# A change to a kernel

A Trainium2 kernel in raw Bass for eight cores. Each change is traced through the code before it is run; then its result is given, and at the end why.

## The inputs

From the reference program:

~~~python
D_MODEL = 1024
BATCH = 8
SEQ = 2048
DEPTH = 2
DEC_BATCH = 128
DEC_SEQ = 1
PAST_LEN = 16384
PAGE_SIZE = 128
N_EVEN = (DEPTH + 1) // 2
N_ODD = DEPTH // 2
D_POOL = D_MODEL // 2
POOL_WINDOWS = (2, 4, 8, 16)
N_POOL_GROUPS = len(POOL_WINDOWS)
POOL_GROUP = D_POOL // N_POOL_GROUPS
POOL_HIST = max(POOL_WINDOWS) - 1
D_CONV = D_MODEL // 2
CONV_WIDTH = 3
CONV_HIST = CONV_WIDTH - 1
D_IN_EVEN = D_POOL + 3 * D_CONV
D_MIX_EVEN = D_POOL + D_CONV
D_GATE = D_MODEL
CHUNK = 128
N_SG_HEADS = 8
SG_HEAD = D_GATE // N_SG_HEADS
D_FF = -(-8 * D_MODEL // (3 * 256)) * 256
EPS = 1e-6
kernel_name = "hybrid_pool_shortconv_chunkgmlp_decode_step"
def setup_inputs(seed: int = 0) -> dict:
    key = jax.random.key(seed)
    ks = jax.random.split(key, 24)
    nrm = lambda k, shape, s: jax.random.normal(k, shape, jnp.float32) * s
    return {
        "x_prompt": nrm(ks[0], (BATCH, SEQ, D_MODEL), 1.0),
        "x_sample": nrm(ks[1], (DEC_BATCH, DEC_SEQ, D_MODEL), 1.0),
        "state_pool": nrm(ks[2], (N_EVEN, DEC_BATCH, POOL_HIST, D_POOL), 1.0),
        "state_conv": nrm(ks[3], (N_EVEN, DEC_BATCH, CONV_HIST, D_CONV), 1.0),
        "norm_mix": 1.0 + nrm(ks[4], (DEPTH, D_MODEL), 0.05),
        "norm_ffn": 1.0 + nrm(ks[5], (DEPTH, D_MODEL), 0.05),
        "norm_final": 1.0 + nrm(ks[6], (D_MODEL,), 0.05),
        "w_in_even": nrm(ks[7], (N_EVEN, D_MODEL, D_IN_EVEN), D_MODEL ** -0.5),
        "w_pool": nrm(ks[8], (N_EVEN, N_POOL_GROUPS, POOL_GROUP, POOL_GROUP), POOL_GROUP ** -0.5),
        "pool_scale": 1.0 + nrm(ks[9], (N_EVEN, D_POOL), 0.1),
        "conv_w": nrm(ks[10], (N_EVEN, CONV_WIDTH, D_CONV), CONV_WIDTH ** -0.5),
        "w_out_even": nrm(ks[11], (N_EVEN, D_MIX_EVEN, D_MODEL), D_MIX_EVEN ** -0.5),
        "w_in_odd": nrm(ks[12], (N_ODD, D_MODEL, 2 * D_GATE), D_MODEL ** -0.5),
        "norm_sg": 1.0 + nrm(ks[13], (N_ODD, D_GATE), 0.05),
        "w_s": nrm(ks[14], (N_ODD, N_SG_HEADS, CHUNK, CHUNK), CHUNK ** -0.5),
        "b_s": 1.0 + nrm(ks[15], (N_ODD, N_SG_HEADS, CHUNK), 0.1),
        "w_out_odd": nrm(ks[16], (N_ODD, D_GATE, D_MODEL), D_GATE ** -0.5),
        "ffn_w_gate": nrm(ks[17], (DEPTH, D_MODEL, D_FF), D_MODEL ** -0.5),
        "ffn_w_up": nrm(ks[18], (DEPTH, D_MODEL, D_FF), D_MODEL ** -0.5),
        "ffn_w_down": nrm(ks[19], (DEPTH, D_FF, D_MODEL), D_FF ** -0.5),
    }
~~~

## The kernel

This version passes the check below.

~~~python
import contextlib
import numpy as np
import concourse.bass as bass
import concourse.mybir as mybir
from concourse.bass_utils import run_bass_kernel_spmd
F32 = mybir.dt.float32
BF16 = mybir.dt.bfloat16
ALU = mybir.AluOpType
AF = mybir.ActivationFunctionType
AX = mybir.AxisListType
ENGS = ("pe", "act", "dve", "pool", "sp")
NCORES = 8
D = 1024
KC = 8
SEQ = 2048
NS = 16
T = SEQ + NS
DFF = 2816
NJ = DFF // 128
EPS = 1e-6
WINS = (2, 4, 8, 16)
WSLOT = 4096
NWSLOT = 3
def cut(widths):
    out, c = [], 0
    for w_ in widths:
        out.append((c, w_))
        c += w_
    assert c == T
    return out
TA = cut([256] * 7 + [272])
TB = cut([512, 512, 512, 256, 272])
TS = TB[3:] + TB[:3]
GROUPS = ((8, 8, 6), (6, 8, 8))
class Mem:
    def __init__(self, nbytes):
        self.segs = [[0, nbytes, None, {}]]
    def _split(self, at):
        for i, s in enumerate(self.segs):
            if s[0] < at < s[1]:
                self.segs.insert(i + 1, [at, s[1], s[2], dict(s[3])])
                s[1] = at
                return
    def over(self, lo, hi):
        self._split(lo)
        self._split(hi)
        return [s for s in self.segs if s[0] < hi and s[1] > lo]
    def write(self, lo, hi, ev):
        self.over(lo, hi)
        i = next(n for n, s in enumerate(self.segs) if s[0] >= lo)
        j = i
        while j < len(self.segs) and self.segs[j][1] <= hi:
            j += 1
        self.segs[i:j] = [[lo, hi, ev, {}]]
class V:
    __slots__ = ("m", "ap", "lo", "hi", "es", "more", "n3")
    def __init__(self, m, ap, lo, hi, es, more=(), n3=0):
        self.m, self.ap, self.lo, self.hi, self.es = m, ap, lo, hi, es
        self.more, self.n3 = more, n3
    def regs(self):
        return ((self.lo, self.hi),) + self.more
    def over(self):
        return [s for lo, hi in self.regs() for s in self.m.over(lo, hi)]
    def cut3(self, n):
        return V(self.m, self.ap.rearrange("p (n t) -> p n t", n=n), self.lo, self.hi, self.es, (), n)
    def __getitem__(self, key):
        a, b = key.start, key.stop
        if self.es == 0:
            return V(self.m, self.ap[:, a:b], self.lo, self.hi, 0)
        return V(self.m, self.ap[:, a:b], self.lo + a * self.es, self.lo + b * self.es, self.es)
class Sched:
    def __init__(self, nc, stack):
        self.nc = nc
        self.stack = stack
        self.ops = {e: [] for e in ENGS}
        self.sems = {}
        self.cnt = {}
        self.seen = {e: {} for e in ENGS}
        for e in ENGS:
            self._sem(e)
    def _sem(self, key):
        if key not in self.sems:
            self.sems[key] = self.stack.enter_context(self.nc.semaphore("s_" + str(key)))
            self.cnt[key] = 0
        return self.sems[key]
    def _waits(self, eng, reads, writes, extra=()):
        deps = {}
        def add(k, v):
            if deps.get(k, 0) < v:
                deps[k] = v
        for b in reads:
            for s in b.over():
                if s[2] is not None:
                    add(*s[2])
        for b in writes:
            for s in b.over():
                if s[2] is not None:
                    add(*s[2])
                for k, v in s[3].items():
                    add(k, v)
        for k, v in extra:
            add(k, v)
        waits = []
        seen = self.seen[eng]
        for k, v in deps.items():
            if k == eng and eng == "pe":
                continue
            if seen.get(k, 0) < v:
                seen[k] = v
                waits.append((k, v))
        return waits
    def _record(self, ev, reads, writes):
        k, v = ev
        for b in reads:
            for s in b.over():
                if s[3].get(k, 0) < v:
                    s[3][k] = v
        for b in writes:
            for lo, hi in b.regs():
                b.m.write(lo, hi, ev)
    def op(self, eng, fn, reads=(), writes=(), extra=()):
        waits = self._waits(eng, reads, writes, extra)
        self.cnt[eng] += 1
        ev = (eng, self.cnt[eng])
        sems = self.sems
        def emit(E, waits=waits, fn=fn, sem=sems[eng]):
            for k, v in waits:
                E.wait_ge(sems[k], v)
            ins = fn(E)
            ins.then_inc(sem, 1)
        self.ops[eng].append(emit)
        self._record(ev, reads, writes)
        return ev
    def dma(self, eng, out, in_, reads=(), writes=(), sem="dma", extra=()):
        waits = self._waits(eng, reads, writes, extra)
        s = self._sem(sem)
        self.cnt[sem] += 16
        ev = (sem, self.cnt[sem])
        sems = self.sems
        def emit(E, waits=waits, s=s):
            for k, v in waits:
                E.wait_ge(sems[k], v)
            E.dma_start(out=out, in_=in_).then_inc(s, 16)
        self.ops[eng].append(emit)
        self._record(ev, reads, writes)
        return ev
    def wait(self, eng, events):
        waits = self._waits(eng, (), (), extra=events)
        sems = self.sems
        def emit(E, waits=waits):
            for k, v in waits:
                E.wait_ge(sems[k], v)
        self.ops[eng].append(emit)
    def emit_all(self):
        nc = self.nc
        with nc.Block() as block:
            @block.tensor
            def _(E):
                for f in self.ops["pe"]:
                    f(E)
            @block.scalar
            def _(E):
                for f in self.ops["act"]:
                    f(E)
            @block.vector
            def _(E):
                for f in self.ops["dve"]:
                    f(E)
            @block.gpsimd
            def _(E):
                for f in self.ops["pool"]:
                    f(E)
            @block.sync
            def _(E):
                for f in self.ops["sp"]:
                    f(E)
def ffn_groups(l):
    gs, j = [], 0
    for n in GROUPS[l]:
        gs.append(list(range(j, j + n)))
        j += n
    assert j == NJ
    return gs
def dn_parts(chunks):
    h = (len(chunks) + 1) // 2
    return [chunks[:h], chunks[h:]]
def weight_plan():
    plan = []
    for g in range(4):
        plan.append((f"in0_p{g}", KC * 128))
    for j in range(4):
        plan.append((f"in0_conv{j}", KC * 384))
    for h in range(2):
        plan.append((f"out0_{h}", KC * 512))
    def ffn(l):
        for g, chunks in enumerate(ffn_groups(l)):
            for jj in sorted(set(j // 2 for j in chunks)):
                plan.append((f"gu{l}_{jj}", 2 * KC * 256))
            for i, part in enumerate(dn_parts(chunks)):
                plan.append((f"dn{l}_{g}_{i}", len(part) * 1024))
    ffn(0)
    for h in range(2):
        plan.append((f"v_{h}", KC * 512))
    for h in range(2):
        plan.append((f"u_{h}", KC * 512))
    for h in range(2):
        plan.append((f"out1_{h}", KC * 512))
    ffn(1)
    offs = {}
    o = 0
    for name, n in plan:
        offs[name] = (o, n)
        o += n
    return plan, offs, o
def _kmajor(w):
    C = w.shape[1]
    return w.reshape(KC, 128, C).transpose(1, 0, 2)
def pack_weights(inp):
    plan, offs, tot = weight_plan()
    out = np.empty((128, tot), np.float32)
    def put(name, arr):
        o, n = offs[name]
        a = np.ascontiguousarray(arr).reshape(128, -1)
        assert a.shape[1] == n, (name, a.shape, n)
        out[:, o:o + n] = a
    wi = inp["w_in_even"][0]
    for g in range(4):
        put(f"in0_p{g}", _kmajor(wi[:, g * 128:(g + 1) * 128]))
    for j in range(4):
        cols = np.concatenate([np.arange(512 + j * 128, 512 + (j + 1) * 128),
                               np.arange(1536 + j * 128, 1536 + (j + 1) * 128),
                               np.arange(1024 + j * 128, 1024 + (j + 1) * 128)])
        put(f"in0_conv{j}", _kmajor(wi[:, cols]))
    wo = inp["w_out_even"][0]
    for h in range(2):
        put(f"out0_{h}", _kmajor(wo[:, h * 512:(h + 1) * 512]))
    for l in range(2):
        wg, wu, wd = inp["ffn_w_gate"][l], inp["ffn_w_up"][l], inp["ffn_w_down"][l]
        for jj in range(NJ // 2):
            g_ = _kmajor(wg[:, jj * 256:(jj + 1) * 256])
            u_ = _kmajor(wu[:, jj * 256:(jj + 1) * 256])
            put(f"gu{l}_{jj}", np.stack([g_, u_], axis=1))
        for g, chunks in enumerate(ffn_groups(l)):
            for i, part in enumerate(dn_parts(chunks)):
                r0, nch = part[0] * 128, len(part)
                put(f"dn{l}_{g}_{i}", wd[r0:r0 + nch * 128, :].reshape(nch, 128, D).transpose(1, 0, 2))
    wio = inp["w_in_odd"][0]
    for h in range(2):
        put(f"v_{h}", _kmajor(wio[:, 1024 + h * 512:1024 + (h + 1) * 512]))
    for h in range(2):
        put(f"u_{h}", _kmajor(wio[:, h * 512:(h + 1) * 512]))
    woo = inp["w_out_odd"][0]
    for h in range(2):
        put(f"out1_{h}", _kmajor(woo[:, h * 512:(h + 1) * 512]))
    return out
VC_NMIX = 0
VC_NFFN = 16
VC_NFIN = 32
VC_PSCALE = 40
VC_CONVW = 44
NVEC = 56
def pack_vecs(inp):
    v = np.empty((128, NVEC), np.float32)
    def cols(a):
        return a.reshape(-1, 128).T
    v[:, VC_NMIX:VC_NMIX + 16] = cols(inp["norm_mix"].reshape(-1))
    v[:, VC_NFFN:VC_NFFN + 16] = cols(inp["norm_ffn"].reshape(-1))
    v[:, VC_NFIN:VC_NFIN + 8] = cols(inp["norm_final"])
    v[:, VC_PSCALE:VC_PSCALE + 4] = cols(inp["pool_scale"][0])
    v[:, VC_CONVW:VC_CONVW + 12] = cols(inp["conv_w"][0].reshape(-1))
    return v
def build_program():
    plan, offs, WTOT = weight_plan()
    nc = bass.Bass("TRN2", target_bir_lowering=False)
    def din(name, shape):
        return nc.dram_tensor(name, list(shape), F32, kind="ExternalInput").ap()
    def dout(name, shape):
        return nc.dram_tensor(name, list(shape), F32, kind="ExternalOutput").ap()
    d_x = din("xT", (128, KC * T))
    d_w = din("wts", (128, WTOT))
    d_vecs = din("vecs", (128, NVEC))
    d_gv = din("gv_rep", (128, D))
    d_wpool = din("wpool", (128, 4 * 128))
    d_wsT = din("wsT", (128, 8 * 128))
    d_ws00 = din("ws00", (16, 8))
    d_bs = din("bs_rep", (128, 8 * 128))
    d_invc = din("invc", (128, 4 * 16))
    d_hp = din("hp", (128, 64 * 16))
    d_hc = din("hc", (128, 64 * 3))
    o_y = dout("yT", (128, KC * T))
    o_pp = dout("o_pp", (128, 4 * 15))
    o_ps = dout("o_ps", (128, 64 * 16))
    o_cp = dout("o_cp", (128, 4 * 2))
    o_cs = dout("o_cs", (128, 64 * 3))
    o_v = dout("o_v", (16, D))
    with contextlib.ExitStack() as st:
        sc = Sched(nc, st)
        def sb(name, n, dt, parts=128):
            t = st.enter_context(nc.sbuf_tensor(name, [parts, n], dt))
            es = 4 if dt == F32 else 2
            return V(Mem(n * es), t[:], 0, n * es, es)
        def as_f32(v):
            return V(v.m, v.ap.bitcast(F32), v.lo, v.hi, 4)
        def as_bf(v):
            return V(v.m, v.ap.bitcast(BF16), v.lo, v.hi, 2)
        def parts(v, n):
            return V(v.m, v.ap[0:n], v.lo, v.hi, v.es)
        x = sb("xTs", KC * T, F32)
        h = sb("hTs", KC * T, BF16)
        mix = sb("mix", 8 * T, BF16)
        R1 = sb("R1", 8704, F32)
        ring = [sb(f"wring{i}", WSLOT, BF16) for i in range(NWSLOT)]
        sq = sb("sqall", 4352, BF16)
        gt = sb("gtmp", 2 * 544, F32)
        vecs = sb("vecs_s", NVEC, F32)
        wpool = sb("wpool_s", 4 * 128, BF16)
        wsT = sb("wsT_s", 8 * 128, BF16)
        ws00 = sb("ws00_s", 8, F32, 16)
        ident16 = sb("ident16", 16, F32, 16)
        diag = sb("diag", 8 * 16, BF16, 16)
        invc = sb("invc_s", 4 * 16, F32)
        opp = sb("opp_sb", 4 * 15, F32)
        hcx = sb("hc_s", 64 * 3, F32)
        ocp = sb("ocp_sb", 4 * 2, F32)
        hsum = sb("hsum", 4 * 16, F32)
        ones = sb("ones", 128, BF16)
        ssv = sb("ssv", 17, F32)
        rsv = sb("rsv", 17, F32)
        small = sb("small", 64, F32)
        banks = []
        for i in range(8):
            t = st.enter_context(nc.psum_tensor(f"bank{i}", [128, 512], F32))
            banks.append(V(Mem(2048), t[:], 0, 2048, 0))
        def xs(c, c0, w):
            b = KC * c0
            if w <= 272:
                return x[b + c * w:b + (c + 1) * w]
            n = w // 256
            ap = x.ap[:, b:b + KC * w].rearrange("p (n c t) -> p n c t", n=n, c=KC)[:, :, c, :]
            at = [(4 * (b + i * KC * 256 + c * 256), 4 * (b + i * KC * 256 + (c + 1) * 256)) for i in range(n)]
            return V(x.m, ap, at[0][0], at[0][1], 4, tuple(at[1:]), n)
        def alike(*vs):
            n = max(v.n3 for v in vs)
            return [v.cut3(n) if n and not v.n3 else v for v in vs]
        def hs(c, c0, w):
            return h[c * T + c0:c * T + c0 + w]
        def ms(s, c0=0, w=T):
            return mix[s * T + c0:s * T + c0 + w]
        st_ = {}
        def nxt(kind, n):
            i = st_.get(kind, 0) % n
            st_[kind] = (i + 1) % n
            return i
        nb = [8]
        def nbank():
            return banks[nxt("bank", nb[0])]
        SPECIAL = {"v_1": mix[6 * T:6 * T + WSLOT], "u_0": mix[4 * T:4 * T + WSLOT]}
        ringed = [p for p in plan if p[0] not in SPECIAL and not p[0].startswith("in0_p")]
        wpos = {}
        for i, (name, n) in enumerate(ringed):
            wpos[name] = (i + 1) % NWSLOT
        wstate = {"issued": 0}
        def wt(name):
            n = offs[name][1]
            if name in SPECIAL:
                return SPECIAL[name][0:n]
            if name.startswith("in0_p"):
                g = int(name[5:])
                return ring[0][g * 1024:(g + 1) * 1024]
            return ring[wpos[name]][0:n]
        def w_load(name):
            o, n = offs[name]
            dst = wt(name)
            key = name if name in SPECIAL or name.startswith("in0_p") else f"w{wpos[name]}"
            sc.dma("pool", dst.ap, d_w[:, o:o + n], writes=[dst], sem=key)
        def w_issue():
            i = wstate["issued"]
            if i < len(ringed):
                w_load(ringed[i][0])
                wstate["issued"] = i + 1
        def load(dst, src, eng="sp", sem="c"):
            sc.dma(eng, dst.ap, src, writes=[dst], sem=sem)
        epsc = small[33:34]
        sc.op("pool", lambda E: E.memset(ones.ap, 1.0 / D), writes=[ones])
        sc.op("pool", lambda E: E.memset(epsc.ap, EPS), writes=[epsc])
        w_load("in0_p0")
        P = [R1[g * (16 + T):(g + 1) * (16 + T)] for g in range(4)]
        hp = as_f32(mix[6 * T:6 * T + 2048])
        xin = []
        for n, (c0, w) in enumerate(TA):
            nh = 2 if n == 0 else 1
            if n == 3:
                sc.wait("sp", [("in0_p2", 16)])
            for hh in range(nh):
                a, b = KC * c0 + hh * KC // nh * w, KC * c0 + (hh + 1) * KC // nh * w
                xin.append(sc.dma("sp", x[a:b].ap, d_x[:, a:b], writes=[x[a:b]], sem=f"xin{n}_{hh}"))
            if n == 0:
                load(vecs, d_vecs, sem="c_vecs")
        load(hp, d_hp, sem="c_hp")
        load(hcx, d_hc, sem="c_hc")
        load(invc, d_invc, sem="c_invc")
        load(ws00, d_ws00, sem="c_ws00")
        for g in range(4):
            sc.op("pool", lambda E, g=g: E.memset(P[g].ap[:, 0:16], 0.0), writes=[P[g][0:16]])
        sc.op("pool", lambda E: E.memset(ident16.ap, 0.0), writes=[ident16])
        sc.op("pool", lambda E: E.affine_select(
            out=ident16.ap, in_=ident16.ap, pattern=[[-1, 16]], compare_op=ALU.not_equal,
            fill=1.0, base=0, channel_multiplier=1), reads=[ident16], writes=[ident16])
        for g in range(1, 4):
            w_load(f"in0_p{g}")
        def act(out, in_, func, eng="act", **kw):
            out, in_ = alike(out, in_)
            rd = [in_] + [v for v in kw.values() if isinstance(v, V)]
            kk = {k: (v.ap if isinstance(v, V) else v) for k, v in kw.items()}
            sc.op("act", lambda E: E.activation(out=out.ap, in_=in_.ap, func=func, **kk), reads=rd, writes=[out])
        def tt(eng, out, a, b, op):
            out, a, b = alike(out, a, b)
            sc.op(eng, lambda E: E.tensor_tensor(out=out.ap, in0=a.ap, in1=b.ap, op=op), reads=[a, b], writes=[out])
        def stt(out, a, s, b, op0, op1):
            sv = s.ap if isinstance(s, V) else s
            out, a, b = alike(out, a, b)
            sc.op("dve", lambda E: E.scalar_tensor_tensor(out=out.ap, in0=a.ap, scalar=sv, in1=b.ap, op0=op0, op1=op1),
                  reads=[a, b] + ([s] if isinstance(s, V) else []), writes=[out])
        def mm(bk, w, pairs, extra_reads=()):
            def f(E):
                last = None
                for i, (l_, r_) in enumerate(pairs):
                    last = E.matmul(bk.ap[:, 0:w], lhsT=l_.ap, rhs=r_.ap, start=(i == 0), stop=(i == len(pairs) - 1))
                return last
            sc.op("pe", f, reads=[v for p in pairs for v in p], writes=[bk])
        sq_of = {}
        def sq_m(m, c0, w, par, pair=True):
            got = sq_of.setdefault(c0, [])
            if m % 2 == 0:
                at = par * 2048 + m * 256
                cur = sq[at:at + w]
            else:
                at = (m // 2) * 512
                cur = as_bf(gt)[at:at + w]
            act(cur, xs(m, c0, w), AF.Square)
            if pair and m % 2 == 1:
                tt("pool", got[-1], got[-1], cur, ALU.add)
            else:
                got.append(cur)
        def rms_sum(c0, w, own):
            bk = banks[6 + nxt("own", 2)] if own else nbank()
            mm(bk, w, [(ones, s) for s in sq_of.pop(c0)])
            act(bk[0:w], bk[0:w], AF.Ln, bias=epsc)
            act(bk[0:w], bk[0:w], AF.Exp, scale=-0.5)
            return bk
        def norm(c0, w, gcol, own=True):
            bk = rms_sum(c0, w, own)
            return [lambda c=c: stt(hs(c, c0, w), xs(c, c0, w), vecs[gcol + c:gcol + c + 1], bk[0:w],
                                    ALU.mult, ALU.mult) for c in range(KC)]
        pending, steps = [], []
        def step(n=3 * KC):
            for f in steps[:n]:
                f()
            del steps[:n]
        def begin():
            steps.extend(pending.pop(0)())
        def xacc(bk, m, c0, w):
            tt("dve", xs(m, c0, w), bk[0:w], xs(m, c0, w), ALU.add)
        def proj(bk, W, wcol, stride, c0, w, src=hs, nk=KC):
            mm(bk, w, [(W[k * stride + wcol:k * stride + wcol + 128], src(k, c0, w)) for k in range(nk)])
        hp3 = hp.ap.rearrange("p (a r) -> p a r", r=16)
        hc3 = hcx.ap.rearrange("p (a r) -> p a r", r=3)
        gts = [gt[0:544], gt[544:1088]]
        def pool_sum(g, k):
            wdw, c0 = WINS[g], k * 512
            cur, off, L = P[g], 16, g + 1
            for i in range(1, L + 1):
                lo = c0 - (wdw - 2 ** i)
                nxt_ = gts[nxt("gtp", 2)]
                o2 = 16 - c0
                n_ = c0 + 512 - lo
                s_ = 2 ** (i - 1)
                a = cur[lo + off:lo + off + n_]
                b = cur[lo + off - s_:lo + off - s_ + n_]
                out = nxt_[lo + o2:lo + o2 + n_]
                sc.op("pool", lambda E, out=out, a=a, b=b: E.tensor_tensor(
                    out=out.ap, in0=a.ap, in1=b.ap, op=ALU.add), reads=[a, b], writes=[out])
                cur, off = nxt_, o2
            return cur[16:528]
        def pool_diff(g, k, S):
            wdw, c0 = WINS[g], k * 512
            stt(ms(g, c0, 512), S, 1.0 / wdw, P[g][16 + c0:16 + c0 + 512], ALU.mult, ALU.subtract)
            if k == 0:
                nf = wdw - 1
                tt("dve", small[0:nf], S[0:nf], invc[g * 16:g * 16 + nf], ALU.mult)
                tt("dve", ms(g, 0, nf), small[0:nf], P[g][16:16 + nf], ALU.subtract)
            if k == 3:
                Ps = P[g][16 + SEQ:16 + T]
                tt("dve", small[16:32], Ps, hsum[g * 16:(g + 1) * 16], ALU.add)
                stt(ms(g, SEQ, NS), small[16:32], 1.0 / wdw, Ps, ALU.mult, ALU.subtract)
        def pool_mm(g, c0, w):
            bk = nbank()
            mm(bk, w, [(wpool[g * 128:(g + 1) * 128], ms(g, c0, w))])
            act(ms(g, c0, w), bk[0:w], AF.Copy, scale=vecs[VC_PSCALE + g:VC_PSCALE + g + 1])
        units = [(g, k) for k in range(4) for g in (3, 2, 1, 0)]
        sums = {}
        TP = [[TB[0]], [TB[1]], [TB[2]], [TB[3], TB[4]]]
        xcs = [as_f32(v[i * 1024:(i + 1) * 1024]) for v in (ms(5, 0, 2048), sq) for i in range(2)]
        ccs = [as_f32(sq[2176 + i * 1028:2176 + (i + 1) * 1028]) for i in range(2)]
        cx = {"it": 0}
        def conv_tile(j, n):
            it = cx["it"]
            (c0, w) = TB[n]
            if it == 0:
                sums[0] = pool_sum(*units[0])
            un = j * 4 + n
            W = wt(f"in0_conv{j}")
            ysrc = as_f32(ms(7, 0, 2048)) if j < 3 else R1[0:1024]
            w0, w1, w2 = (vecs[VC_CONVW + i * 4 + j:VC_CONVW + i * 4 + j + 1] for i in range(3))
            bx, bc, bb = nbank(), nbank(), nbank()
            proj(bx, W, 0, 384, c0, w)
            proj(bc, W, 128, 384, c0, w)
            proj(bb, W, 256, 384, c0, w)
            xc, cc, yb = xcs[(j > 0) * 2 + it % 2], ccs[it % 2], ysrc[(it % 2) * 512:(it % 2) * 512 + 512]
            if n == 0:
                sc.op("dve", lambda E, cc=cc: E.memset(cc.ap[:, 0:2], 0.0), writes=[cc[0:2]])
            act(xc[0:w], bx[0:w], AF.Copy)
            tt("dve", cc[2:2 + w], bc[0:w], xc[0:w], ALU.mult)
            if n < 4:
                pool_diff(*units[un], sums.pop(un))
                if un + 1 < 16:
                    sums[un + 1] = pool_sum(*units[un + 1])
            pw = min(c0 + w, SEQ) - c0
            hsg = hc3[:, j * 16:(j + 1) * 16]
            act(bx[0:pw], cc[0:pw], AF.Copy, scale=w0)
            if n < 4:
                act(ccs[(it + 1) % 2][0:2], cc[w:w + 2], AF.Copy)
            if n == 4:
                sc.op("act", lambda E, bx=bx, hsg=hsg, w0=w0: E.activation(
                    out=bx.ap[:, 256:272], in_=hsg[:, :, 0:1].rearrange("p s o -> p (s o)"), func=AF.Copy,
                    scale=w0.ap), reads=[hcx, vecs], writes=[bx])
            stt(bx[0:pw], cc[1:1 + pw], w1, bx[0:pw], ALU.mult, ALU.add)
            if n == 4:
                sc.op("dve", lambda E, bx=bx, hsg=hsg, w1=w1: E.scalar_tensor_tensor(
                    out=bx.ap[:, 256:272], in0=hsg[:, :, 1:2].rearrange("p s o -> p (s o)"), scalar=w1.ap,
                    in1=bx.ap[:, 256:272], op0=ALU.mult, op1=ALU.add), reads=[hcx, vecs, bx], writes=[bx])
            stt(yb[0:w], cc[2:2 + w], w2, bx[0:w], ALU.mult, ALU.add)
            tt("dve", ms(4 + j, c0, w), bb[0:w], yb[0:w], ALU.mult)
            if n == 4:
                act(ocp[j * 2:(j + 1) * 2], cc[256:258], AF.Copy)
                sc.op("act", lambda E, cc=cc, hsg=hsg: E.activation(
                    out=hsg[:, :, 2:3], in_=cc.ap[:, 258:274].rearrange("p (s o) -> p s o", o=1),
                    func=AF.Copy), reads=[cc[258:274]], writes=[hcx])
            for g, k in (units[max(un - 2, 0):max(un - 1, 0)] if n < 4 else []):
                for tl in TP[k]:
                    pool_mm(g, *tl)
            cx["it"] += 1
        sc.op("act", lambda E: E.activation(out=small.ap[:, 40:41], in_=epsc.ap, func=AF.Ln),
              reads=[epsc], writes=[small[40:41]])
        def sq0(n):
            c0, w = TA[n]
            sqs = [sq[c * 272:c * 272 + w] for c in range(KC)]
            for c in range(KC):
                if c in (2, 5, 7):
                    tt("pool" if n > 0 else "dve", sqs[c], xs(c, c0, w), xs(c, c0, w), ALU.mult)
                else:
                    act(sqs[c], xs(c, c0, w), AF.Square)
            sq_of[c0] = [sqs[c] for c in (0, 1, 3, 4, 6, 2, 5, 7)]
        def states():
            for g, wdw in enumerate(WINS):
                sc.op("dve", lambda E, g=g, wdw=wdw: E.tensor_reduce(
                    out=hsum.ap[:, g * 16:(g + 1) * 16], in_=hp3[:, g * 16:(g + 1) * 16, 15 - (wdw - 1):15],
                    axis=AX.X, op=ALU.add), reads=[hp], writes=[hsum[g * 16:(g + 1) * 16]])
            for g in range(4):
                sc.op("act", lambda E, g=g: E.activation(
                    out=hp3[:, g * 16:(g + 1) * 16, 15:16],
                    in_=P[g].ap[:, 16 + SEQ:16 + T].rearrange("p (s o) -> p s o", o=1), func=AF.Copy),
                    reads=[P[g][16 + SEQ:16 + T]], writes=[hp])
                act(opp[g * 15:(g + 1) * 15], P[g][16 + SEQ - 15:16 + SEQ], AF.Copy)
            sc.dma("sp", o_ps, hp.ap, reads=[hp], sem="out_ps")
            sc.dma("sp", o_pp, opp.ap, reads=[opp], sem="out")
        def norm0(n):
            steps.extend(norm(*TA[n], VC_NMIX, own=False))
            step()
        sq0(0)
        norm0(0)
        sq0(1)
        for n, (c0, w) in enumerate(TA):
            for g in range(4):
                if n == 0 and g == 1:
                    norm0(1)
                    sq0(2)
                if g == 2 and n + 2 < len(TA):
                    norm0(n + 2)
                    if n + 3 < len(TA):
                        sq0(n + 3)
                bk = nbank()
                W = wt(f"in0_p{g}")
                if g == 0:
                    for k in range(KC):
                        sc.op("pe", lambda E, bk=bk, W=W, k=k, c0=c0, w=w: E.matmul(
                            bk.ap[:, 0:w], lhsT=W[k * 128:(k + 1) * 128].ap, rhs=hs(k, c0, w).ap,
                            start=(k == 0), stop=(k == KC - 1)),
                            reads=[W[k * 128:(k + 1) * 128], hs(k, c0, w)], writes=[bk])
                else:
                    proj(bk, W, 0, 128, c0, w)
                act(P[g][16 + c0:16 + c0 + w], bk[0:w], AF.Copy)
            if n in (2, 5):
                w_issue()
            if n == 3:
                load(wpool, d_wpool, eng="pool", sem="c_wpool")
            if n == 5:
                conv_tile(0, 0)
            if n == 6:
                conv_tile(0, 1)
        for j in range(4):
            for n in range(len(TB)):
                if j == 0 and n < 2:
                    continue
                if (j, n) == (0, 4):
                    states()
                conv_tile(j, n)
                if cx["it"] in (3, 6, 11):
                    w_issue()
        w_issue()
        w_issue()
        sc.dma("sp", o_cp, ocp.ap, reads=[ocp], sem="out")
        sc.dma("sp", o_cs, hcx.ap, reads=[hcx], sem="out")
        def x_tiles(order, block, after, tail_singles=False):
            done = None
            for n, (c0, w) in enumerate(order):
                lastn = n == len(order) - 1
                for m in range(KC):
                    if done and m == 4:
                        steps.extend(after(*done))
                    xacc(block(n, m, c0, w), m, c0, w)
                    sq_m(m, c0, w, n % 2, pair=not (tail_singles and lastn and m >= 6))
                    if m != 4:
                        step(1)
                done = (c0, w)
            pending.append(lambda t=done: after(*t))
        def out_proj(prefix, gcol, order):
            W = [wt(f"{prefix}_{hh}") for hh in range(2)]
            def block(n, m, c0, w):
                bk = nbank()
                proj(bk, W[m // 4], (m % 4) * 128, 512, c0, w, src=ms)
                if n == 0 and m % 2 == 0 and left:
                    pool_mm(*left.pop(0))
                return bk
            x_tiles(order, block, lambda c0, w: norm(c0, w, gcol))
            w_issue()
            w_issue()
        nb[0] = 6
        left = [(g, *tl) for tl in TP[3] for g, k in units[14:]]
        out_proj("out0", VC_NFFN + 0, TB[:1] + TB[3:] + TB[1:3])
        wsT_f = R1[0:1024]
        def late_setup():
            load(wsT_f, d_wsT, sem="c_wsT")
            sc.op("pool", lambda E: E.affine_select(
                out=wsT_f.ap.rearrange("p (h t) -> p h t", h=8),
                in_=wsT_f.ap.rearrange("p (h t) -> p h t", h=8),
                pattern=[[0, 8], [1, 128]], compare_op=ALU.is_ge, fill=0.0, base=0,
                channel_multiplier=-1), reads=[wsT_f], writes=[wsT_f])
            sc.op("pool", lambda E: E.tensor_copy(out=wsT.ap, in_=wsT_f.ap), reads=[wsT_f], writes=[wsT])
            for hh in range(8):
                sc.op("dve", lambda E, hh=hh: E.tensor_scalar(
                    out=diag.ap[:, hh * 16:(hh + 1) * 16], in0=ident16.ap, scalar1=ws00.ap[:, hh:hh + 1], scalar2=None,
                    op0=ALU.mult), reads=[ident16, ws00], writes=[diag[hh * 16:(hh + 1) * 16]])
        def ffn(l, after_tile, last):
            groups = ffn_groups(l)
            gtb = [gt[0:512], gt[544:1056]]
            late = []
            for g, chunks in enumerate(groups):
                for jj in sorted(set(j // 2 for j in chunks)):
                    W = wt(f"gu{l}_{jj}")
                    for (c0, w) in TS:
                        for ch in range(2):
                            s = 2 * jj + ch - chunks[0]
                            bg, bu = nbank(), nbank()
                            proj(bg, W, ch * 128, 256, c0, w)
                            proj(bu, W, KC * 256 + ch * 128, 256, c0, w)
                            def evict(s=s, bg=bg, bu=bu, c0=c0, w=w):
                                gi = gtb[nxt("gtmp", 2)]
                                act(gi[0:w], bg[0:w], AF.Silu)
                                tt("dve", ms(s, c0, w), bu[0:w], gi[0:w], ALU.mult)
                            late.append(evict)
                            if pending:
                                if len(late) < 2:
                                    step()
                                    continue
                                begin()
                            for f in late:
                                f()
                            late.clear()
                            step(2)
                    w_issue()
                tail = g == len(groups) - 1
                ps = [wt(f"dn{l}_{g}_{i}") for i in range(2)]
                np0 = len(dn_parts(chunks)[0])
                def block(n, m, c0, w, ps=ps, np0=np0, chunks=chunks):
                    bk = nbank()
                    prs = []
                    for jl in range(len(chunks)):
                        W, o = (ps[0], jl) if jl < np0 else (ps[1], jl - np0)
                        prs.append((W[o * 1024 + m * 128:o * 1024 + (m + 1) * 128], ms(jl, c0, w)))
                    mm(bk, w, prs)
                    return bk
                if tail:
                    x_tiles(TB if last else TS, block, after_tile, tail_singles=last)
                else:
                    for n, (c0, w) in enumerate(TS):
                        for m in range(KC):
                            xacc(block(n, m, c0, w), m, c0, w)
                w_issue()
                w_issue()
                if l == 0 and g == 0:
                    late_setup()
                if l == 0 and g == 1:
                    w_load("v_1")
            if last:
                begin()
                step()
        ffn(0, lambda c0, w: norm(c0, w, VC_NMIX + 8), False)
        w_load("u_0")
        gv = as_f32(ms(1, 0, 2048))
        vt2 = [as_f32(ms(2 + i, 0, 2048)) for i in range(2)]
        junk = ms(0, 0, 1024)
        bsr = as_f32(sq[2304:2304 + 2048])
        vout = parts(as_f32(sq[0:2048]), 16)
        nh = small[32:33]
        sc.op("pool", lambda E: E.memset(nh.ap, -0.5), writes=[nh])
        load(gv, d_gv, sem="c_gv")
        vN = as_bf(R1[0:17 * 512])
        def vn(i, hh):
            return vN[i * 1024 + hh * 128:i * 1024 + (hh + 1) * 128]
        for iv, i in enumerate([12, 13, 14, 15, 16] + list(range(12))):
            nt = 128 if i < 16 else 16
            t0 = i * 128
            if pending:
                step()
            vt = parts(vt2[iv % 2], nt)
            for hh in range(2):
                W = wt(f"v_{hh}")
                bk = nbank()
                def f(E, bk=bk, W=W, t0=t0, nt=nt):
                    last = None
                    for k in range(KC):
                        last = E.matmul(bk.ap[0:nt, :], lhsT=hs(k, t0, nt).ap, rhs=W[k * 512:(k + 1) * 512].ap,
                                        start=(k == 0), stop=(k == KC - 1))
                    return last
                sc.op("pe", f, reads=[W] + [hs(k, t0, nt) for k in range(KC)], writes=[bk])
                if hh == 1:
                    if pending:
                        begin()
                    for bk_, h_ in ((prev, 0), (bk, 1)):
                        act(vt[h_ * 512:(h_ + 1) * 512], parts(bk_, nt), AF.Gelu)
                prev = bk
            ss, rs = parts(ssv[i:i + 1], nt), parts(rsv[i:i + 1], nt)
            sc.op("act", lambda E, vt=vt, ss=ss, nt=nt: E.activation(
                out=junk.ap[0:nt], in_=vt.ap, func=AF.Square, accum_out=ss.ap),
                reads=[vt], writes=[junk, ss])
            sc.op("dve", lambda E, ss=ss: E.tensor_scalar(
                out=ss.ap, in0=ss.ap, scalar1=1.0 / D, scalar2=EPS,
                op0=ALU.mult, op1=ALU.add), reads=[ss], writes=[ss])
            sc.op("pool", lambda E, ss=ss, rs=rs, nt=nt: E.tensor_tensor(
                out=rs.ap, in0=ss.ap, in1=nh.ap[0:nt], op=ALU.pow), reads=[ss, nh], writes=[rs])
            stt(parts(vN[i * 1024:(i + 1) * 1024], nt), vt, rs, parts(gv, nt), ALU.mult, ALU.mult)
            if i == 16:
                stt(vout, vt, rs, parts(gv, nt), ALU.mult, ALU.mult)
                sc.dma("sp", o_v, vout.ap, reads=[vout], sem="out_v")
            step(1)
            if iv == 8:
                load(bsr, d_bs, sem="c_bs")
        w_issue()
        gtb = [gt[0:512], gt[544:1056]]
        for hh in range(8):
            W = wt(f"u_{hh // 4}")
            for (c0, w) in TS:
                bu, bm = nbank(), nbank()
                proj(bu, W, (hh % 4) * 128, 512, c0, w)
                gi = gtb[nxt("gtmp", 2)]
                act(gi[0:w], bu[0:w], AF.Gelu)
                pw = min(c0 + w, SEQ) - c0
                nq, q0 = pw // 128, c0 // 128
                has_s = c0 + w > SEQ
                def f(E, bm=bm, hh=hh, pw=pw, nq=nq, q0=q0, has_s=has_s):
                    last = None
                    for q in range(nq):
                        last = E.matmul(bm.ap[:, q * 128:(q + 1) * 128], lhsT=vn(q0 + q, hh).ap,
                                        rhs=wsT.ap[:, hh * 128:(hh + 1) * 128], start=(q == 0),
                                        stop=(q == nq - 1 and not has_s), skip_group_check=True)
                    if has_s:
                        last = E.matmul(bm.ap[:, pw:pw + NS], lhsT=vn(16, hh).ap[0:16],
                                        rhs=diag.ap[0:16, hh * 16:(hh + 1) * 16], start=False, stop=True,
                                        skip_group_check=True)
                    return last
                rd = [wsT] + [vn(q0 + q, hh) for q in range(nq)]
                if has_s:
                    rd += [diag, vn(16, hh)]
                sc.op("pe", f, reads=rd, writes=[bm])
                brow = bsr[hh * 128:(hh + 1) * 128]
                sc.op("dve", lambda E, bm=bm, brow=brow, nq=nq, pw=pw: E.tensor_tensor(
                    out=bm.ap[:, 0:pw].rearrange("p (q t) -> p q t", q=nq),
                    in0=bm.ap[:, 0:pw].rearrange("p (q t) -> p q t", q=nq),
                    in1=brow.ap.unsqueeze(1).broadcast_to([128, nq, 128]), op=ALU.add),
                    reads=[bm, brow], writes=[bm])
                if has_s:
                    sc.op("dve", lambda E, bm=bm, brow=brow, pw=pw: E.tensor_scalar(
                        out=bm.ap[:, pw:pw + NS], in0=bm.ap[:, pw:pw + NS], scalar1=brow.ap[:, 0:1], scalar2=None,
                        op0=ALU.add), reads=[bm, brow], writes=[bm])
                tt("dve", ms(hh, c0, w), bm[0:w], gi[0:w], ALU.mult)
            if hh == 7:
                w_issue()
        out_proj("out1", VC_NFFN + 8, TS)
        def final_tile(c0, w):
            lastt = c0 + w == T
            bk = rms_sum(c0, w, True)
            def chunk(c):
                stt(xs(c, c0, w), xs(c, c0, w), vecs[VC_NFIN + c:VC_NFIN + c + 1], bk[0:w], ALU.mult, ALU.mult)
                n = 2 if lastt else 8
                if c % n == n - 1:
                    a, b = KC * c0 + (c + 1 - n) * w, KC * c0 + (c + 1) * w
                    q = "act" if lastt and c in (1, 5) else "sp"
                    sc.dma(q, o_y[:, a:b], x[a:b].ap, reads=[x[a:b]], sem="out" if q == "sp" else "out2")
            return [lambda c=c: chunk(c) for c in range(KC)]
        ffn(1, final_tile, True)
        sc.wait("sp", [(k, sc.cnt[k]) for k in ("out", "out2", "out_ps", "out_v")])
        sc.emit_all()
    return nc
_NC_CACHE = {}
def _get_program():
    if "nc" not in _NC_CACHE:
        _NC_CACHE["nc"] = build_program()
    return _NC_CACHE["nc"]
def _feat_major(a):
    n = a.shape[0]
    return a.T.reshape(KC, 128, n).transpose(1, 0, 2)
def kernel(x_prompt, x_sample, state_pool, state_conv, norm_mix, norm_ffn, norm_final,
           w_in_even, w_pool, pool_scale, conv_w, w_out_even,
           w_in_odd, norm_sg, w_s, b_s, w_out_odd,
           ffn_w_gate, ffn_w_up, ffn_w_down):
    inp = dict(x_prompt=x_prompt, x_sample=x_sample, state_pool=state_pool, state_conv=state_conv,
               norm_mix=norm_mix, norm_ffn=norm_ffn, norm_final=norm_final, w_in_even=w_in_even,
               w_pool=w_pool, pool_scale=pool_scale, conv_w=conv_w, w_out_even=w_out_even,
               w_in_odd=w_in_odd, norm_sg=norm_sg, w_s=w_s, b_s=b_s, w_out_odd=w_out_odd,
               ffn_w_gate=ffn_w_gate, ffn_w_up=ffn_w_up, ffn_w_down=ffn_w_down)
    inp = {k: np.asarray(v, dtype=np.float32) for k, v in inp.items()}
    nc = _get_program()
    wts = pack_weights(inp)
    vecs = pack_vecs(inp)
    gv_rep = np.ascontiguousarray(np.broadcast_to(inp["norm_sg"][0][None, :], (128, D)))
    wpool = np.ascontiguousarray(inp["w_pool"][0].transpose(1, 0, 2)).reshape(128, 512)
    wsT = np.ascontiguousarray(inp["w_s"][0].transpose(2, 0, 1)).reshape(128, 1024)
    ws00 = np.ascontiguousarray(np.broadcast_to(inp["w_s"][0][:, 0, 0][None, :], (16, 8)))
    bs = np.ascontiguousarray(np.broadcast_to(inp["b_s"][0].reshape(1, 1024), (128, 1024)))
    invc = np.empty((128, 4, 16), np.float32)
    for g, w in enumerate(WINS):
        invc[:, g, :] = 1.0 / np.minimum(np.arange(16) + 1, w).astype(np.float32)
    invc = invc.reshape(128, 64)
    in_maps = []
    for c in range(NCORES):
        xs = inp["x_sample"][c * NS:(c + 1) * NS, 0, :]
        xfm = np.concatenate([_feat_major(inp["x_prompt"][c]), _feat_major(xs)], axis=2)
        xT = np.ascontiguousarray(np.concatenate(
            [xfm[:, :, c0_:c0_ + w_].reshape(128, KC * w_) for (c0_, w_) in TA], axis=1))
        hp = np.zeros((128, 4, NS, 16), np.float32)
        hp[..., 0:15] = (inp["state_pool"][0, c * NS:(c + 1) * NS].reshape(NS, 15, 4, 128)
                         .transpose(3, 2, 0, 1))
        hc = np.zeros((128, 4, NS, 3), np.float32)
        hc[..., 0:2] = (inp["state_conv"][0, c * NS:(c + 1) * NS].reshape(NS, 2, 4, 128)
                        .transpose(3, 2, 0, 1))
        in_maps.append({"xT": xT, "wts": wts, "vecs": vecs, "gv_rep": gv_rep, "wpool": wpool,
                        "wsT": wsT, "ws00": ws00, "bs_rep": bs, "invc": invc,
                        "hp": hp.reshape(128, 1024), "hc": hc.reshape(128, 192)})
    res = run_bass_kernel_spmd(nc, in_maps, core_ids=list(range(NCORES)))
    R = res.results
    y_prompt = np.empty((NCORES, SEQ, D), np.float32)
    y_sample = np.empty((NCORES * NS, 1, D), np.float32)
    pool_p = np.empty((1, NCORES, 15, 512), np.float32)
    pool_s = np.empty((1, NCORES * NS, 15, 512), np.float32)
    conv_p = np.empty((1, NCORES, 2, 512), np.float32)
    conv_s = np.empty((1, NCORES * NS, 2, 512), np.float32)
    v_s = np.empty((1, NCORES * NS, 1, D), np.float32)
    for c in range(NCORES):
        r = R[c]
        yflat = np.asarray(r["yT"]).reshape(128, KC * T)
        yT = np.empty((128, KC, T), np.float32)
        for (c0_, w_) in TA:
            yT[:, :, c0_:c0_ + w_] = yflat[:, KC * c0_:KC * (c0_ + w_)].reshape(128, KC, w_)
        y_prompt[c] = yT[:, :, :SEQ].transpose(2, 1, 0).reshape(SEQ, D)
        y_sample[c * NS:(c + 1) * NS, 0] = yT[:, :, SEQ:].transpose(2, 1, 0).reshape(NS, D)
        pool_p[0, c] = np.asarray(r["o_pp"]).reshape(128, 4, 15).transpose(2, 1, 0).reshape(15, 512)
        pool_s[0, c * NS:(c + 1) * NS] = (np.asarray(r["o_ps"]).reshape(128, 4, NS, 16)[..., 1:16]
                                          .transpose(2, 3, 1, 0).reshape(NS, 15, 512))
        conv_p[0, c] = np.asarray(r["o_cp"]).reshape(128, 4, 2).transpose(2, 1, 0).reshape(2, 512)
        conv_s[0, c * NS:(c + 1) * NS] = (np.asarray(r["o_cs"]).reshape(128, 4, NS, 3)[..., 1:3]
                                          .transpose(2, 3, 1, 0).reshape(NS, 2, 512))
        v_s[0, c * NS:(c + 1) * NS, 0] = np.asarray(r["o_v"]).reshape(NS, D)
    return (y_prompt, y_sample, pool_p, pool_s, conv_p, conv_s, v_s)
~~~

## The check

Each version is built for the chip and then run in the instruction-level simulator with its race detector on. The run must end, and the outputs must be finite and agree with the reference within bounds. A version can fail by a data race, a semaphore race, a deadlock, NaN or inf, wrong values, a read of memory that it has not written, or a refusal by the build. The simulator fills memory that was never written with NaN and refuses most reads of bytes that still belong to an earlier tile. The race detector takes semaphore waits and drains, with what follows from them, as order. Queue order serves between TensorE's matmuls and transposes, except in the row-tile case below; on another engine it does not order a compute instruction's write after an earlier compute instruction's read, whatever the distance. It also counts as data races, when nothing orders them, two engines on one PSUM bank and 32-partition quadrant, reads included; two matmuls from different row tiles of one tiling mode into one bank and quadrant; and two Pool instructions in which different Q7 cores both read or both write the same 16 partitions, the cores being counted from each operand's start partition. A wait on an engine's compute instruction covers its earlier compute instructions. Most reads of SBUF or PSUM bytes last written under another tensor's name are refused, padding included.

## Change 1, to the kernel above

~~~diff
--- before.py
+++ after.py
@@ -453,6 +453,7 @@
             return [lambda c=c: stt(hs(c, c0, w), xs(c, c0, w), vecs[gcol + c:gcol + c + 1], bk[0:w],
                                     ALU.mult, ALU.mult) for c in range(KC)]
         pending, steps = [], []
+        SIDE = (1, 4, 6)
         def step(n=3 * KC):
             for f in steps[:n]:
                 f()
@@ -626,10 +627,12 @@
             for n, (c0, w) in enumerate(order):
                 lastn = n == len(order) - 1
                 for m in range(KC):
-                    if done and m == 4:
+                    if done and m == (3 if tail_singles and lastn else 4):
                         steps.extend(after(*done))
                     xacc(block(n, m, c0, w), m, c0, w)
                     sq_m(m, c0, w, n % 2, pair=not (tail_singles and lastn and m >= 6))
+                    if tail_singles and c0 >= 1024 and m in SIDE:
+                        act(xs(m, c0, w), xs(m, c0, w), AF.Copy, scale=vecs[VC_NFIN + m:VC_NFIN + m + 1])
                     if m != 4:
                         step(1)
                 done = (c0, w)
@@ -807,16 +810,24 @@
             if hh == 7:
                 w_issue()
         out_proj("out1", VC_NFFN + 8, TS)
+        rsb = [R1[i * 512:(i + 1) * 512] for i in range(2)]
         def final_tile(c0, w):
             lastt = c0 + w == T
             bk = rms_sum(c0, w, True)
+            side = SIDE if c0 >= 1024 else ()
+            if side:
+                rs = rsb[nxt("rsb", 2)]
+                act(rs[0:w], bk[0:w], AF.Copy)
+                for c in side:
+                    tt("pool", xs(c, c0, w), xs(c, c0, w), rs[0:w], ALU.mult)
             def chunk(c):
-                stt(xs(c, c0, w), xs(c, c0, w), vecs[VC_NFIN + c:VC_NFIN + c + 1], bk[0:w], ALU.mult, ALU.mult)
-                n = 2 if lastt else 8
-                if c % n == n - 1:
-                    a, b = KC * c0 + (c + 1 - n) * w, KC * c0 + (c + 1) * w
-                    q = "act" if lastt and c in (1, 5) else "sp"
-                    sc.dma(q, o_y[:, a:b], x[a:b].ap, reads=[x[a:b]], sem="out" if q == "sp" else "out2")
+                if c not in side:
+                    stt(xs(c, c0, w), xs(c, c0, w), vecs[VC_NFIN + c:VC_NFIN + c + 1], bk[0:w], ALU.mult, ALU.mult)
+                if c % 2 == 1:
+                    for a0, aw in ([(c0, 256), (c0 + 256, 256)] if w == 512 else [(c0, w)]):
+                        a, b = KC * a0 + (c - 1) * aw, KC * a0 + (c + 1) * aw
+                        q = "act" if lastt and c in (1, 5) else "sp"
+                        sc.dma(q, o_y[:, a:b], x[a:b].ap, reads=[x[a:b]], sem="out" if q == "sp" else "out2")
             return [lambda c=c: chunk(c) for c in range(KC)]
         ffn(1, final_tile, True)
         sc.wait("sp", [(k, sc.cnt[k]) for k in ("out", "out2", "out_ps", "out_v")])
~~~

### Trace

1. The hunks, in order.
- Hunk 1 adds `SIDE = (1, 4, 6)`.
- Hunk 2a moves `after(*done)` to m == 3 on the last tile when `tail_singles` is set, which is only in `ffn(1, ...)` with order TB.
- Hunk 2b adds an in-place ScalarE Copy on `xs(m)` with a pointer scale `vecs[32+m]`, for c0 >= 1024 and m in SIDE.
- Hunk 3a adds `rsb`, two views of R1: bytes 0..2048 and 2048..4096.
- Hunk 3b adds a ScalarE copy from the own bank (6 or 7) to `rs`, and three Pool multiplies on x. The DVE `stt` is skipped for the side chunks.
- Hunk 3c issues the output DMAs per chunk pair and per 256 columns on every tile, on semaphores `out` and `out2`.

2. Does the earlier `after` see all squares? TB is (0,512), (512,512), (1024,512), (1536,256), (1792,272). At n=4, m=3, `after(1536,256)` pops `sq_of[1536]`, which was completed during n=3. Its four buffers are at `par*2048 + m*256` with par 1, elements 2048, 2560, 3072 and 3584 onwards, 256 wide. Tile n=4 has par 0 and writes sq at 0, 512, 1024 and 1536, 272 wide, so the highest end is 1808, below 2048. The odd squares go to `gt`; for paired m they are added into the even buffer straight away. The two tiles share no buffer that is still needed.

3. Do the steps drain?
- n=3, m=4 adds 8 steps for tile 1024. Steps c=0,1,2 run at m=5,6,7.
- n=4, m=0,1,2 run c=3,4,5.
- m=3 extends with tile 1536's eight steps and runs c=6 of tile 1024.
- m=4 runs none; m=5 runs c=7; m=6,7 run c=0,1 of tile 1536.
- Six remain. `begin()` adds 8, and `step()` runs up to 24, so all 14 are emitted.

4. Own banks. `nxt("own", 2)` alternates: tile 1024 takes bank A, tile 1536 bank B, tile 1792 bank A again. `begin()` writes A for tile 1792 after tile 1024's last read (c=7 at m=5) is recorded, so `_waits` adds the DVE reader. Tile 1536's write to B follows tile 512's steps, which ended at n=3, m=5−1 or earlier (c=3..6 at m=0..3, then c=7 at m=5). Correction: at n=3, m=4 `after(1024)` is called while c=7 of tile 512 is still queued; tile 512 holds B and tile 1024 writes A, so they differ. Tile 1536 writes B at n=4, m=3, after that c=7 was emitted at n=3, m=5. This shifts step 3 by one: n=3, m=5 runs tile 512's c=7, so tile 1024's c=0,1 run at m=6,7, c=2,3,4 at n=4 m=0..2, c=5 at m=3, c=6 at m=5, c=7 at m=6, and tile 1536's c=0 at m=7. Seven remain plus 8, which is 15, within 24. Tile 1024's reads of A are still all emitted before `begin()`.

5. Arithmetic of the side chunks. `sq_m` squares `xs(m)` before the Copy scales it, and both run on ScalarE. `_waits` skips same-engine waits only for `pe`, so the Copy waits on the Square's `act` count. The Pool then multiplies by `rs`, giving x·g·rstd, the same product as the `stt`. The conditions agree: `c0 >= 1024` in both places, and `tail_singles` holds only where `final_tile` is the `after`. No later `xacc` touches these columns.

6. Operands. The Copy's scale is a [128,1] SBUF pointer, which the Trainium skill page "ScalarE: Activation LUTs" lists as a legal scale. For w=512, `xs` has `n3=2`, and `alike` cuts `rs[0:512]` to "p (n t)" with n=2, matching shape [128,2,256]. The Pool multiply reads x and R1, both SBUF, so no PSUM operand reaches GpSimd. All operands start at partition 0, so every Q7 core keeps its own partitions. R1 is one tensor name; `rs[0:w]` is written by the copy before the Pool reads it, and the write waits on the last `vN` readers through `R1.m`. `rsb` reuse at tile 1792 waits on the Pool readers of tile 1024.

7. The new PSUM read. `act(rs[0:w], bk[0:w], AF.Copy)` has `reads=[bk]`, `writes=[rs]`. `_record` puts its event in the bank's reader set `s[3]`. The last writer `s[2]` stays the `Exp` activation, one `act` count earlier. Call Exp's count N; the copy is N+1.

8. Who reads the bank next? `chunk(0)` emits `stt(... bk[0:w] ...)` on DVE with `bk` in `reads`. For reads, `_waits` adds only `s[2]`, which is ("act", N). Readers in `s[3]` are added only for writes, and the `stt` writes x, not the bank. So the `stt` does not wait for N+1 through the bank. In the passing code every ScalarE access to this bank in `rms_sum` was a write, so DVE always waited for the last one.

9. Is N+1 covered by another wait that DVE meets first? For tile 1024, `after` runs at n=3, m=4, and `chunk(0)` is emitted at m=6. The DVE instructions between are `xacc` at m=4,5,6 and tile 512's `chunk(7)`.
- Each `xacc` waits on PE for its rotating bank and on earlier accesses of `xs(m,1536)`, last read by ScalarE far earlier.
- The PE block matmuls wait on `ms` and on the DVE reader of their bank; the last ScalarE wait on PE is for squares before the `rms_sum` matmul, all below N.
- `chunk(7)` of tile 512 waits on bank B's Exp and x accesses, all below N.
- `chunk(0)` writes `xs(0,1024)`, whose readers are the Square of n=2, below N.
No wait reaches N+1. The Pool multiplies do wait on N+1, but DVE does not wait on them, because c=0 is not a side chunk.

10. Once Exp completes, ScalarE starts the copy out of bank A and DVE may start `stt` reading the same bank on all 128 partitions. The Trainium skill page "PSUM — Partial Sum Buffer" states that a ScalarE read with a VectorE read on one bank and quadrant collides, and the check counts reads. The last tile repeats the pattern: `begin()` emits the copy and `step()` emits tile 1792's `chunk(0)` with only Exp as its ScalarE wait.

11. The output DMAs. For w=512, a = 8·a0 + (c−1)·256 matches the layout `b + i*KC*256 + c*256` in `xs`. For c0=0, c=1: [0,512) and [2048,2560); c=7: [1536,2048) and [3584,4096). All bytes are covered once. Each DMA reads `x[a:b]` and so waits on DVE and Pool writers. `out` and `out2` are waited on only at their final totals, so no partial count is used.

12. Weighing. Values, shapes, R1 use and DMA coverage close on their lines. The one open fault is the unordered pair on the own bank: ScalarE's copy at N+1 and DVE's `stt` for chunk 0, first on tile 1024 and again on later tiles. The missing order holds on every schedule. The forecast is a data race, as a PSUM bank conflict.

Verdict before the run: it fails with a data race (chance of passing: 6 in 100).

### Result

The version failed with a data race.

~~~text
PsumBankConflict: PSUM bank conflict (core 0): DVE READ(bank7) and the earlier Activation READ(bank7) both use PSUM bank 7, partitions 0-31, and nothing orders them: the earlier instruction is Activation instruction #685 and engine DVE is only synchronized with Activation instructions through #684.
Prior Instruction I-10609 : ACT Activation out=[dt.float32@R1_set:[[8704, 128], [1, 512]]] in=[dt.float32@bank7_set:[[512, 128], [1, 512]], 0, 1, 0] func=ActivationFunctionType.Copy  update:S[s_act]++1
Current Instruction I-13186 : DVE TensorScalarPtr out=[dt.float32@xTs_set+8192:[[16512, 128], [2048, 2], [1, 256]]] in=[dt.float32@xTs_set+8192:[[16512, 128], [2048, 2], [1, 256]], dt.float32@vecs_s_set+32:[[56, 128], [1, 1]], dt.float32@bank7_set:[[512, 128], [1, 512]]] op0=AluOpType.mult reverse0=False op1=AluOpType.mult reverse1=False apply_transpose=False is_tensor_scalar_addr=False is_scalar_tensor_tensor=True is_tensor_tensor_scan=False negate_second_output=False  update:S[s_dve]++1
  F
~~~

## Trying a fix

Steps 8 to 10 found this fault: Activation #685 is `act(rs[0:w], bk[0:w], AF.Copy)`, and tile 1024's chunk 0 `stt` knows Activation only through #684, the Exp, on bank7. A repair must order the two reads or remove one of them; reading `rs` removes the DVE read.

~~~diff
--- before.py
+++ after.py
@@ -816,4 +816,5 @@
             bk = rms_sum(c0, w, True)
             side = SIDE if c0 >= 1024 else ()
+            rs = bk
             if side:
                 rs = rsb[nxt("rsb", 2)]
@@ -823,5 +824,5 @@
             def chunk(c):
                 if c not in side:
-                    stt(xs(c, c0, w), xs(c, c0, w), vecs[VC_NFIN + c:VC_NFIN + c + 1], bk[0:w], ALU.mult, ALU.mult)
+                    stt(xs(c, c0, w), xs(c, c0, w), vecs[VC_NFIN + c:VC_NFIN + c + 1], rs[0:w], ALU.mult, ALU.mult)
                 if c % 2 == 1:
                     for a0, aw in ([(c0, 256), (c0 + 256, 256)] if w == 512 else [(c0, w)]):
~~~

On the last three tiles only ScalarE reads the own bank after its Exp; DVE reads `rs`, whose last writer is the copy, so each `stt` waits for it. The new risk is reuse of `rsb[0]` by tile 1792: tile 1024's DVE and Pool reads are all emitted before `begin()`, so the write waits for both. Shapes are cut by `alike` as for the bank. A second hidden fault seems unlikely. Chance of passing: 92 in 100.

The patched version passed the check.

The run confirms that the failing pair is gone and bears out the forecast on reusing `rsb[0]`; it shows nothing of a chip, where the patched version was not run. The patch cures the fault: after the `Exp`, DVE no longer reads that bank on the side tiles. Each `stt` of those tiles now waits for the copy. Listing the bank among the copy's `writes` should also serve, untested.

## Why change 1 failed

The rule that decides it, from the Trainium skill page "PSUM — Partial Sum Buffer" and from the check's text, is that two engines that use one bank and quadrant with nothing to order them can collide, reads included. Before the change the in-place `Exp` was the last ScalarE access and a write, so the writer wait covered them all. That page reports status 1004 and mostly wrong data for colliding readers on a chip (not run here).

The trace in hindsight. Step 8 decided it: readers wait only on `s[2]`. The patched version leaves that tracker rule alone and makes it serve: `rs` is written by the Copy, so a reader of `rs` waits for it.

Step 3 is false: "Steps c=0,1,2 run at m=5,6,7". Leftovers pile up, since 8 steps are added and 7 run per tile.

Step 4's recount is still short. One old step is still queued when n=2, m=4 adds eight, and two when n=3, m=4 does, so n=2 m=6,7 run tile 512's c=0,1. At n=3, m=0..3 run c=2..5 and m=5,6 run c=6,7. For tile 512, "c=7 at m=5" is m=6; tile 1024's c=7 is at n=4, m=7, still before `begin()`. "Seven remain plus 8, which is 15" is 8 plus 8, 16.

Step 9's "`chunk(0)` is emitted at m=6" is m=7. The extra `xacc` and `chunk(6)` add no wait on the Copy. Its "the last ScalarE wait on PE is for squares" is also false: tile 1024's squares are all paired, so that matmul waits on Pool's adds, and its ScalarE wait is for the bank's previous `Exp`, tile 0's; that is still below N.

Step 1's "per 256 columns on every tile" misses the last tile, which goes out in pieces of 272 columns.

To carry over. When a change adds a read of a PSUM bank on a second engine under a dependency tracker that orders a read only against writers, check that the two engines' reads of that bank are ordered, in either direction. Reads by two engines on one bank and quadrant need an order between them, from a semaphore wait or from what follows from other waits.
